# Multi-layer network forward pass: gated linear, sparse and mixed attention, PEER

A Trainium2 kernel in Tile, and a series of changes to it. Each change is traced through the code, then its result is given.

Activations are split into high and low float32r parts, and `mm3` adds three products per block into PSUM tiles from `ps()`, a pool of eight slots of [128, 512] fp32. In `nsa` the generator `heads` pipelines sixteen heads: `scores(h)` makes masked exponentials on ScalarE, `turned` transposes them on TensorE, `values` multiplies by V, and `outs(f)` writes block f of `oh` and `ol`. For h below 16 one iteration has two yields, so the paired `step()` calls complete iteration h in outer iteration h, heads 0 to 3 being interleaved with the last queries. `Residual.step` projects one weight unit u, reading blocks `k` = 2u and 2u + 1 of `oh` and `ol` into two PSUM tiles held until `finish`. Dependencies follow the order in which the code reads and writes a tile, and a slot is reused once the last reader of its old tile is done.

## The inputs

The reference program's inputs, by name, type and shape:

~~~text
x: float32 [1, 256, 1024]
norm_mix: float32 [2, 1024]
norm_ffn: float32 [2, 1024]
gla_w_in: float32 [1, 1024, 3088]
gla_w_alpha_up: float32 [1, 16, 512]
gla_b_alpha: float32 [1, 512]
gla_norm: float32 [1, 4, 256]
gla_w_o: float32 [1, 1024, 1024]
kv_norm: float32 [1024]
nsa_w_kv: float32 [1024, 1536]
cmp_pe_k: float32 [32, 64]
cmp_pe_v: float32 [32, 64]
cmp_k_w1: float32 [2048, 256]
cmp_k_w2: float32 [256, 64]
cmp_v_w1: float32 [2048, 256]
cmp_v_w2: float32 [256, 64]
nsa_w_in: float32 [1, 1024, 1072]
nsa_w_o: float32 [1, 1024, 1024]
ffn_w_up: float32 [2, 1024, 5632]
ffn_conv_w: float32 [2, 3, 5632]
ffn_conv_b: float32 [2, 5632]
ffn_w_down: float32 [2, 2816, 1024]
norm_final: float32 [1024]
meta_tokens_2: float32 [16, 1024]
norm_mix_2: float32 [1, 1024]
w_in_2: float32 [1, 1024, 3600]
conv_qk_2: float32 [1, 4, 1024]
b_igate_2: float32 [1, 4]
b_fgate_m_2: float32 [1, 4]
m_out_norm_2: float32 [1, 512]
b_fgate_f_2: float32 [1, 8]
f_q_norm_2: float32 [1, 64]
f_k_norm_2: float32 [1, 64]
w_out_2: float32 [1, 1024, 1024]
norm_ffn_2: float32 [1, 1024]
peer_query_2: float32 [1, 1024, 2048]
peer_sub_keys_2: float32 [1, 8, 2, 128, 128]
peer_u_2: float32 [1, 16384, 1024]
peer_v_2: float32 [1, 16384, 1024]
~~~

## The kernel

This version passes the check below. Parts that the changes do not touch are left out, as marked.

~~~python
from contextlib import ExitStack
import concourse.bass as bass
import concourse.tile as tile
from concourse import mybir
F32 = mybir.dt.float32
F32R = mybir.dt.float32r
BF = mybir.dt.bfloat16
I32 = mybir.dt.int32
U32 = mybir.dt.uint32
AF = mybir.ActivationFunctionType
ALU = mybir.AluOpType
AX = mybir.AxisListType.X
PSUM = bass.MemoryType.PSUM
D = 1024
KT = 8
T = 256
NMETA = 16
L2 = T + NMETA
FF = 2816
NF = FF // 128
EPS = 1e-6
NEG = -1e30
class Pack:
    def __init__(self):
        self.parts, self.at, self.n = [], {}, 0
    def add(self, name, a):
        import numpy as np
        a = np.asarray(a, dtype=np.float32).reshape(128, -1)
        self.at[name] = (self.n, self.n + a.shape[1])
        self.n += a.shape[1]
        self.parts.append(a)
    def array(self):
        import numpy as np
        return np.ascontiguousarray(np.concatenate(self.parts, axis=1))
GAINS = ("mix0", "gla", "ffn0", "kv", "mix1", "ffn1", "fin", "mix2", "ffn2")
GLA_LEVELS = (64, 32, 16, 8, 4, 2, 1)
MASKED = (16, 8, 4, 2, 1)
def prep(inp):
# ... lines 39 to 41 left out
    def cols(v):
        return v.reshape(-1, 128).T
    def wunits(w):
        k, f = w.shape
        return np.ascontiguousarray(w.reshape(k // 128, 128, f // 128, 128).transpose(2, 1, 0, 3)).reshape(f // 128, 128, k)
    def tunits(w):
        k, f = w.shape
        return np.ascontiguousarray(w.reshape(k // 256, 2, 128, f // 512, 512).transpose(3, 0, 2, 1, 4)).reshape(f // 512 * (k // 256), 128, 1024)
    A = {}
# ... lines 51 to 64 left out
    PG = Pack()
# ... lines 66 to 83 left out
    PN = Pack()
# ... lines 85 to 87 left out
    PN.add("cos", np.tile(np.cos(ang), (4, 1)))
    PN.add("sin", np.tile(np.sin(ang), (4, 1)))
# ... lines 90 to 119 left out
    PM = Pack()
# ... lines 121 to 142 left out
class Net:
    RAW, SPL = 4, 4
    TT = ((0, 128), (128, 128))
    TM = ((0, NMETA), (NMETA, 128), (NMETA + 128, 128))
    def __init__(self, tc, A, at, stack):
# ... lines 148 to 156 left out
        self.pp = stack.enter_context(tc.tile_pool(name="ps", bufs=8, space=PSUM))
# ... lines 158 to 163 left out
    def pool(self, name, stack=None, side=None):
        return (stack or self.es).enter_context(self.tc.tile_pool(name=name, bufs=1, side=side, reuse_waits="tile"))
    def t(self, pool, shape, dt=F32, tag=None, bufs=None):
# ... lines 167 to 172 left out
        return pool.tile(shape, dt, name=f"{tag or 'v'}_{self.k}", **kw)
    def ps(self):
        self.k += 1
        return self.pp.tile([128, 512], F32, name=f"ps_{self.k}", tag="ps")
    def consts(self, name, pool):
        n = self.A[name].shape[1]
        t = self.t(pool, [128, n])
        self.nc.scalar.dma_start(t, self.A[name])
        self.ctiles[name] = t
    def cc(self, what, src="c0"):
        a, b = self.at[src][what]
        return self.ctiles[src][:, a:b]
    def tick(self, n=1):
        for _ in range(n):
            while self.bg:
                try:
                    next(self.bg[0])
                    break
                except StopIteration:
                    self.bg.pop(0)
    def drain(self):
        while self.bg:
            self.tick()
# ... lines 196 to 204 left out
    def split(self, hi, lo, src):
        self.nc.scalar.activation(hi, src, AF.Copy)
        self.nc.vector.tensor_sub(lo, src, hi.bitcast(F32))
    def mm3(self, o, lh, ll, rh, rl, first, last):
        nc = self.nc
        nc.tensor.matmul(o, lh, rh, start=first, stop=False)
        nc.tensor.matmul(o, lh, rl, start=False, stop=False)
        nc.tensor.matmul(o, ll, rh, start=False, stop=last)
    def unit_w(self, ap, xh, xl, n, o):
        hi, lo = self.unit(ap)
        for k in range(KT):
            s = slice(k * 128, (k + 1) * 128)
            self.mm3(o, hi[:, s], lo[:, s], xh[:, k, :n], xl[:, k, :n], k == 0, k == KT - 1)
# ... lines 218 to 239 left out
    def root(self, pool, v, n, scale):
        r = self.t(pool, [128, n])
        self.nc.gpsimd.tensor_scalar(r, v, scale, EPS, op0=ALU.mult, op1=ALU.add)
        self.nc.gpsimd.tensor_tensor(r, r, self.neg[:, :n], op=ALU.pow)
        return r
# ... lines 245 to 266 left out
    def close_right(self):
        self.right.close()
    def xt(self, pool=None, n=T, tag="xt"):
        return [self.t(pool or self.ap, [128, KT, n], F32R, tag=tag + c, bufs=1) for c in "hl"]
    def turn_half(self, xn, hi, lo, k, at):
        p = self.ps()
        for j in range(4):
            self.nc.tensor.transpose(p[:, j * 128:(j + 1) * 128], xn[:, j * 128:(j + 1) * 128], self.ident)
        src = p.rearrange("p (k t) -> p k t", k=4)
        self.split(hi[:, k:k + 4, at:at + 128], lo[:, k:k + 4, at:at + 128], src)
    class Norm:
        def __init__(self, net, x, dests, at=0):
            self.n, self.x, self.dests, self.at = net, x, dests, at
            self.src = x
            self.ss = net.t(net.rp, [128, 4])
            self.xn = {}
        def half(self, t, g):
            return self.x[:, t, g * 512:(g + 1) * 512]
        def square(self, ss, t, g, x):
            sq = self.n.t(self.n.rp, [128, 512], BF, tag="sq", bufs=1)
            self.n.nc.vector.scalar_tensor_tensor(sq, x, 1.0 / D, x, op0=ALU.mult, op1=ALU.mult, accum_out=ss[:, 2 * t + g:2 * t + g + 1])
        def stat(self, t, g):
            self.square(self.ss, t, g, self.half(t, g))
        def pow(self, v):
            r = self.n.t(self.n.rp, [128, 1], tag="nr", bufs=4)
            self.n.nc.gpsimd.tensor_tensor(r, v, self.n.neg[:, 0:1], op=ALU.pow)
            return r
        def root(self, t):
            v = self.n.t(self.n.rp, [128, 1], tag="nv", bufs=4)
            self.n.nc.gpsimd.tensor_scalar(v, self.ss[:, 2 * t:2 * t + 1], self.ss[:, 2 * t + 1:2 * t + 2], EPS, op0=ALU.add, op1=ALU.add)
            return self.pow(v)
        def scale(self, t, i):
            for g in range(2):
                c = slice(g * 512, (g + 1) * 512)
                xn = self.xn[t, g, i] = self.n.t(self.n.rp, [128, 512], tag="xn", bufs=3)
                self.n.nc.vector.scalar_tensor_tensor(xn, self.src[:, t, c], self.rs[t], self.n.gains[self.dests[i][0]][:, c],
                                                      op0=ALU.mult, op1=ALU.mult)
        rs = {}
        def start(self, t):
            self.rs = {**self.rs, t: self.root(t)}
            self.scale(t, 0)
        def turn(self, t, g, i=0):
            _, hi, lo = self.dests[i]
            self.n.turn_half(self.xn[t, g, i], hi, lo, 4 * g, self.at + t * 128)
# ... lines 311 to 318 left out
        def __init__(self, net, x, dests, at):
            super().__init__(net, x, dests, at)
            self.s2 = net.t(net.rp, [128, 4])
            self.src = net.t(net.rp, [128, 2, D])
        def square(self, ss, t, g, x):
            sq = self.n.t(self.n.rp, [128, 512], BF, tag="sq", bufs=1)
            self.n.nc.scalar.activation(sq, x, AF.Square, scale=1.0 / 32.0, accum_out=ss[:, 2 * t + g:2 * t + g + 1])
        def stat(self, t, g):
            c = slice(g * 512, (g + 1) * 512)
            self.n.nc.vector.tensor_mul(self.src[:, t, c], self.half(t, g), self.n.gains["fin"][:, c])
            self.square(self.ss, t, g, self.half(t, g))
            self.square(self.s2, t, g, self.src[:, t, c])
# ... lines 331 to 339 left out
        def start(self, t):
            super().start(t)
            self.n.nc.scalar.activation(self.x[:, t], self.src[:, t], AF.Copy, scale=self.r)
    def add_half(self, nrm, t, g, p):
        h = nrm.half(t, g)
        self.nc.vector.tensor_add(h, p, h)
        nrm.stat(t, g)
    class Residual:
        def __init__(self, net, units, xh, xl):
            self.n, self.units, self.xh, self.xl = net, units, xh, xl
            self.ps = None
            self.done = 0
        def prod(self, ps, t, u, un):
            hi, lo = un
            for j in range(2):
                k, s = 2 * u + j, slice(512 * j, 512 * j + 512)
                a = slice(t * 128, t * 128 + 128)
                self.n.mm3(ps[t], self.xh[:, k, a], self.xl[:, k, a], hi[:, s], lo[:, s], k == 0, k == KT - 1)
        def step(self):
            if not self.ps:
                self.ps = [self.n.ps() for _ in range(2)]
            un = self.n.unit(self.units[self.done])
            for t in range(2):
                self.prod(self.ps, t, self.done, un)
            self.done += 1
        def finish(self, nrm, fill=None):
            n = self.n
            while self.done < 4:
                self.step()
                n.tick()
            for t in range(2):
# ... lines 371 to 391 left out
        def prod(i):
            a = slice(tt[i][0], tt[i][0] + 128)
            for u in range(4):
                for j in range(2):
                    k, s = 2 * u + j, slice(512 * j, 512 * j + 512)
                    self.mm3(ps[i], xh[:, k, a], xl[:, k, a], un[u][0][:, s], un[u][1][:, s], k == 0, k == KT - 1)
        for i in range(len(tt) - 1):
            prod(i)
        def rest():
            prod(len(tt) - 1)
            return ps
# ... lines 403 to 419 left out
    def gla(self):
        nc = self.nc
        with ExitStack() as es:
# ... lines 423 to 439 left out
            E = {}
# ... lines 441 to 443 left out
            def view(a, m):
                return a.rearrange("p (n u m) -> p n u m", u=2, m=m)
# ... lines 446 to 577 left out
    def ffn(self, l, after, lead):
        nc = self.nc
        with ExitStack() as es:
# ... lines 581 to 603 left out
            def prod(f, t, g):
                hi, lo = un[f]
                s, w = slice(t * 128, t * 128 + 128), slice(512 * g, 512 * g + 512)
                self.mm3(ps[t][g], gh[:, f, s], gl[:, f, s], hi[:, w], lo[:, w], f == 0, f == NF - 1)
            un = {}
            LAST = 4
# ... lines 610 to 641 left out
    def load_w1(self, i):
        if i < 8:
            n, i = "kv"[i // 4], i % 4
            w = self.w1[n, i] = self.t(self.rp, [128, 4, 256])
            self.nc.sync.dma_start(w, self.A[f"cw1{n}"][:, 4 * i:4 * i + 4])
    def before_nsa(self):
        self.open_right(["kv", "mix1"])
        self.consts("cn", self.kp)
        self.kh, self.kl = self.xt(self.rp, tag="kt")
        self.w1 = {}
        return lambda: self.Norm(self, self.x, [("kv", self.kh, self.kl), ("mix1", self.xh, self.xl)])
    def nsa(self):
        nc = self.nc
        cn = lambda n: self.cc(n, "cn")
        with ExitStack() as es:
# ... lines 657 to 677 left out
                nc.tensor.matmul(p, cn("rot"), raw.rearrange("p j t -> p (j t)"), start=True, stop=True)
                u = self.t(sp, [128, 2, T], tag="rp", bufs=1)
                nc.vector.tensor_mul(u, p.rearrange("p (j t) -> p j t", j=2), cn("sin")[:, None, :].to_broadcast([128, 2, T]))
                nc.gpsimd.tensor_mul(dst, raw, cn("cos")[:, None, :].to_broadcast([128, 2, T]))
                nc.vector.tensor_add(dst, dst, u)
            def rope_later(*a):
                yield
                rope(*a)
                yield
            xs = {}
            def spread(n, raw):
                yield
                xx = xs[n] = [self.t(sp, [128, 520]) for i in range(2)]
                nc.gpsimd.memset(xx[1][:, 512:], 0.0)
                for e in range(2):
                    p = self.ps()
                    nc.tensor.matmul(p, cn(f"dup{e}"), raw.rearrange("p j t -> p (j t)"), start=True, stop=True)
                    src = p.rearrange("p (j b s u) -> p j b s u", j=2, b=16, u=2)
                    for par in range(2):
                        r = slice(64 * par, 64 * par + 64)
                        for i in range(2):
                            nc.vector.tensor_add(xx[i][:, :512].rearrange("p (j e b s) -> p j e b s", j=2, e=2, s=8)[r, :, e],
                                                 src[r, :, :, :, par],
                                                 cn(f"pe{n}")[r, 8 * i:8 * i + 8][:, None, None, :].to_broadcast([64, 2, 16, 8]))
                yield
            def compress(n):
                xx = xs[n]
                ph = self.ps()
                for jj in range(16):
                    src = xx[jj // 8].rearrange("p (n s) -> p n s", s=8)[:, jj // 8:jj // 8 + 64, jj % 8]
                    for u in range(2):
                        mm(ph[:, u * 64:(u + 1) * 64], w1[n, jj // 4][:, jj % 4, u * 128:(u + 1) * 128], src, jj == u == 0, jj == 15)
                    if jj % 4 == 3:
                        yield
                gT = self.t(sp, [128, 2, 64], tag="geT", bufs=1)
                nc.scalar.activation(gT.rearrange("p u n -> p (u n)"), ph[:, :128], AF.Gelu_apprx_tanh)
                yield
                p = self.ps()
                if n == "k":
                    for u in range(2):
                        nc.tensor.matmul(p[:, :64], cn("w2k")[:, u * 128:(u + 1) * 128], gT[:, u], start=u == 0, stop=u == 1)
                    for par in range(2):
                        r = slice(64 * par, 64 * par + 64)
                        nc.vector.tensor_copy(kc[r, :, par, :15], p[r, :64].rearrange("p (j u n) -> p j u n", j=2, u=2)[:, :, par, :15])
                    yield
                    return
                for h in range(4):
                    for u in range(2):
                        nc.tensor.matmul(p[:15, h * 64:(h + 1) * 64], gT[:, u, h * 16:h * 16 + 15], cn("w2v")[:, u * 64:(u + 1) * 64],
                                         start=u == 0, stop=u == 1)
                nc.vector.tensor_copy(vc[:15], p[:15, :256])
                yield
                p = self.ps()
                nc.tensor.matmul(p[:, :256], cn("rep")[:16], vc, start=True, stop=True)
                for j in range(2):
                    nc.vector.tensor_mul(vblk[:, 4 * j:4 * j + 4],
                                         p[:, j * 128:(j + 1) * 128].rearrange("p (u d) -> p u d", u=2)[:, None].to_broadcast([128, 4, 2, 64]),
                                         cn("blk").rearrange("p (g u) -> p g u", u=2)[:, :, :, None].to_broadcast([128, 4, 2, 64]))
                yield
            def evac_kv(i, p):
                raw = self.t(sp, [128, 2, T], tag="kraw", bufs=2)
                nc.scalar.activation(raw.rearrange("p j t -> p (j t)"), p, AF.Copy)
                self.bg.insert(0, spread("kv"[i], raw) if i < 2 else rope_later(kT[:, i - 2], raw))
                if i < 2:
                    self.bg.append(compress("kv"[i]))
            ps = self.rest()
            for t in range(2):
                nc.scalar.activation(vs[:, t], ps[t], AF.Copy)
            sec = self.nrm.second()
            self.bg.append(sec)
            self.gemm_w(self.A["kv_a"], kh, kl, T, evac_kv, per=2, ticks=2)
            for _ in sec:
                pass
            p = self.ps()
            self.unit_w(self.A["nsa_q"][0], xh, xl, T, p[:, :T])
            def gates(p):
                e = self.t(sp, [48, T])
                nc.scalar.activation(e, p[:48, :T], AF.Exp, scale=-1.0)
                yield
                p = self.ps()
                for t in range(2):
                    nc.tensor.transpose(p[:, t * 48:(t + 1) * 48], e[:, t * 128:(t + 1) * 128], self.ident[:48, :48])
                gf = gt.rearrange("p t c -> p (t c)")
                nc.vector.tensor_scalar(gf, p[:, :96], 1.0, None, op0=ALU.add)
                nc.vector.reciprocal(gf, gf)
                yield
            self.bg.append(gates(p))
            def comp(j):
                pc = [self.ps() for _ in range(2)]
                ct = self.t(sp, [128, T], tag="ct", bufs=1)
                for i in range(2):
                    for g in range(2):
                        f = 2 * i + g
                        nc.tensor.matmul(pc[i][32 * f:32 * f + 32, :T], kc[:, j].rearrange("p u n -> p (u n)"), qT[:, 4 * j + f],
                                         start=True, stop=True, tile_position=(0, 32 * f))
                    a = slice(64 * i, 64 * i + 64)
                    nc.scalar.activation(ct[a], pc[i][a, :T], AF.Copy)
                yield
                p = self.ps()
                for t in range(2):
                    nc.tensor.transpose(p[:, t * 128:(t + 1) * 128], ct[:, t * 128:(t + 1) * 128], self.ident)
                sc = self.t(sp, [128, 2, 8, 16], tag="csc", bufs=1)
                full = [128, 2, 8, 16]
                m = self.t(sp, [128, 16], tag="cm", bufs=1)
                flat = sc.rearrange("p t h n -> p (t h) n")
                mk = lambda n: cn(n).rearrange("p (t n) -> p t n", t=2)[:, :, None].to_broadcast(full)
                mb = m[:, :, None].to_broadcast([128, 16, 16])
                nc.vector.tensor_add(sc, p[:, :256].rearrange("p (t h n) -> p t h n", t=2, h=8), mk("cmask"))
                nc.vector.tensor_reduce(m, flat, axis=AX, op=ALU.max)
                nc.vector.tensor_sub(flat, flat, mb)
                nc.scalar.activation(sc, sc, AF.Exp)
                yield
                nc.vector.tensor_mul(sc, sc, mk("cones"))
                nc.vector.tensor_reduce(m, flat, axis=AX, op=ALU.add)
                nc.vector.tensor_scalar(m, m, 1e-30, None, op0=ALU.max)
                nc.vector.reciprocal(m, m)
                m3 = m.rearrange("p (t h) -> p t h", t=2)
                nc.vector.tensor_mul(m3, m3, gt[:, :, 8 * j:8 * j + 8])
                nc.vector.tensor_mul(flat, flat, mb)
                yield
                p = self.ps()
                for t in range(2):
                    nc.tensor.transpose(p[:, t * 128:(t + 1) * 128], sc[:, t].rearrange("p h n -> p (h n)"), self.ident)
                nc.scalar.activation(pcT[:, j], p[:, :T], AF.Copy)
                yield
            S, SC, PT, PO, P0 = {}, {}, {}, {}, {}
            def scores(h):
                f, par = divmod(h, 2)
                j = f // 4
                r = slice(64 * par, 64 * par + 64)
                b1, b0 = self.ps(), self.ps()
                for br in range(2):
                    mm(b1[:, br * 256:(br + 1) * 256], qr[r, f, 128:], kT[r, br, j], br == 0)
                mm(b1.rearrange("p (u k) -> p u k", u=2)[:, :, 128:], bid, bcm[:, None, :].to_broadcast([128, 2, 128]), last=True)
                for br in range(2):
                    mm(b0[:, br * 128:(br + 1) * 128], qr[r, f, :128], kT[r, br, j, :128], br == 0)
                mm(b0[:, :256], bid, bcm[:, None, :].to_broadcast([128, 2, 128]), last=True)
                m = self.t(s2, [128, 2, 2], tag="sm", bufs=3)
                if par == 0:
                    SC[f] = self.t(s2, [128, 2, 2, 2], tag="ssum", bufs=3)
                s = SC[f]
                pr = {}
                for t, b, n in ((1, b1, 256), (0, b0, 128)):
                    bv = b[:, :2 * n].rearrange("p (u k) -> p u k", u=2)
                    nc.vector.tensor_reduce(m[:, t], bv, axis=AX, op=ALU.max)
                    nc.vector.tensor_scalar(m[:, t], m[:, t], -1.0, None, op0=ALU.mult)
                    q = pr[t] = self.t(s2, [128, 2, n], tag=f"p{t}", bufs=3)
                    for br in range(2):
                        nc.scalar.activation(q[:, br], bv[:, br], AF.Exp, bias=m[:, t, br:br + 1], accum_out=s[:, t, br, par:par + 1])
                S[h] = pr
                if par:
                    nc.vector.reciprocal(s, s)
                    nc.vector.tensor_mul(s, s, gt[:, :, 16:48].rearrange("p t (b f h) -> p t b f h", b=2, h=2)[:, :, :, f])
            def turned(h):
                f, par = divmod(h, 2)
                pr = S.pop(h)
                p1 = self.ps()
                for c in range(2):
                    for br in range(2):
                        nc.tensor.transpose(p1[:, (2 * c + br) * 128:(2 * c + br + 1) * 128], pr[1][:, br, c * 128:(c + 1) * 128], self.ident)
                if par == 0:
                    P0[f] = self.ps()
                p0 = P0[f]
                for br in range(2):
                    nc.tensor.transpose(p0[:, (2 * par + br) * 128:(2 * par + br + 1) * 128], pr[0][:, br], self.ident)
                t1 = PT[h] = self.t(s2, [128, 2, 2, 128], tag="pt1", bufs=3)
                nc.scalar.activation(t1.rearrange("p c u k -> p (c u k)"), p1, AF.Copy)
                if par:
                    t0 = PT[f, 0] = self.t(s2, [128, 2, 2, 128], tag="pt0", bufs=2)
                    nc.vector.tensor_copy(t0.rearrange("p h u k -> p (h u k)"), p0)
            def values(f):
                j = f // 4
                po = self.ps().rearrange("p (t u h d) -> p t u h d", t=2, u=2, h=2)
                t0 = PT.pop((f, 0))
                for par in range(2):
                    t1 = PT.pop(2 * f + par)
                    hk = 2 * j + par
                    for br in range(2):
                        c = slice(br * 256 + hk * 64, br * 256 + hk * 64 + 64)
                        mm(po[:, 1, br, par], t1[:, 0, br], vs[:, 0, c], par == br == 0)
                        mm(po[:, 1, br, par], t1[:, 1, br], vs[:, 1, c])
                        mm(po[:, 0, br, par], t0[:, par, br], vs[:, 0, c], last=True)
                u = self.t(s2, [128, 2, 2, 2, 64], tag="ou", bufs=2)
                fl = lambda a: a.rearrange("p t u h d -> p (t u h) d")
                nc.vector.tensor_mul(fl(u), fl(po), SC.pop(f).rearrange("p t u h -> p (t u h)")[:, :, None].to_broadcast([128, 8, 64]))
                o = PO[f] = self.t(s2, [128, 2, 128], tag="os", bufs=2)
                nc.gpsimd.tensor_add(o.rearrange("p t (h d) -> p t h d", h=2), u[:, :, 0], u[:, :, 1])
            def outs(f):
                o = PO.pop(f)
                p = self.ps()[:, :T]
                mm(p, vblk[:, f].rearrange("p u d -> p (u d)"), pcT[:, f // 4], True)
                for t in range(2):
                    mm(p[:, t * 128:(t + 1) * 128], o[:, t], self.ident, last=True)
                self.split(oh[:, f], ol[:, f], p)
            def heads():
                LA = 1
                for h in range(16 + 2 * LA + 3):
                    if h < 16:
                        scores(h)
                        yield
                    i = h - LA
                    if 0 <= i < 16:
                        turned(i)
                    i = h - LA - 2
                    if 0 <= i < 16 and i % 2 == 0:
                        values(i // 2)
                    i = h - LA - 4
                    if 0 <= i < 16 and i % 2 == 0:
                        outs(i // 2)
                    yield
            qu = self.A["nsa_q"][1:]
            qp = {}
            def query(f):
                i, j = divmod(f, 2)
                if j == 0:
                    qp[i] = self.ps()
                self.unit_w(qu[f], xh, xl, T, qp[i][:, j * T:(j + 1) * T])
                if j:
                    q = qT[:, 2 * i:2 * i + 2]
                    nc.scalar.activation(q.rearrange("p j t -> p (j t)"), qp.pop(i), AF.Copy, scale=0.125)
            def ropes(i):
                rope(qr[:, 2 * i:2 * i + 2], qT[:, 2 * i:2 * i + 2])
            for f in range(4):
                query(f)
                self.tick()
                if f == 2:
                    ropes(0)
            self.drain()
            self.close_right()
            self.open_right(["ffn1"])
            s2 = self.pool("nsa2", es)
            oh, ol = self.xt(s2)
            res = self.Residual(self, self.A["nsa_o"], oh, ol)
            c0, c1 = comp(0), comp(1)
            self.bg += [c0, c1]
            hg = heads()
            step = lambda: next(hg, None)
            query(4)
            ropes(1)
            self.tick()
            step()
            step()
            query(5)
            self.tick()
            step()
            step()
            self.tick()
            query(6)
            ropes(2)
            self.tick()
            step()
            step()
            query(7)
            self.tick()
            step()
            step()
            ropes(3)
            for h in range(4, 16):
                self.tick()
                step()
                step()
                if h in (8, 12, 15):
                    res.step()
            for _ in hg:
                pass
            nrm = self.Norm(self, self.x, [("ffn1", self.xh, self.xl)])
            res.finish(nrm)
    def before_mix2(self):
        nc = self.nc
        self.open_right(["fin", "mix2"])
        meta = self.t(self.rp, [NMETA, D])
        nc.scalar.dma_start(meta, self.A["meta"])
        def make():
            ss = self.t(self.rp, [NMETA, 1])
            sq = self.t(self.rp, [NMETA, D])
            nc.scalar.activation(sq, meta, AF.Square, accum_out=ss)
            r = self.rstd(self.rp, ss, 1, 1.0 / D)
            nc.vector.scalar_tensor_tensor(sq, meta, r, self.gains["mix2"][:NMETA], op0=ALU.mult, op1=ALU.mult)
            p = self.ps()
            for k in range(KT):
                nc.tensor.transpose(p[:, k * NMETA:(k + 1) * NMETA], sq[:, k * 128:(k + 1) * 128], self.ident[:NMETA, :NMETA])
            self.split(self.xh[:, :, :NMETA], self.xl[:, :, :NMETA], p[:, :KT * NMETA].rearrange("p (k t) -> p k t", k=KT))
            return self.Norm2(self, self.x, [("mix2", self.xh, self.xl)], NMETA)
        return make
    def mix2(self):
        nc = self.nc
        cm = lambda n: self.cc(n, "cm")
        with ExitStack() as es:
            sp = self.pool("mix2", es)
            self.consts("cm", sp)
            bcm = self.t(sp, [128, 128], BF)
            bid = self.t(sp, [128, 128], BF)
            nc.gpsimd.tensor_copy(bcm, cm("causal"))
            nc.gpsimd.tensor_copy(bid, self.ident)
            sel = self.t(sp, [128, 12], F32R)
            nc.vector.tensor_copy(sel, cm("sel"))
            gqk = self.t(sp, [128, 1])
            nc.vector.scalar_tensor_tensor(gqk, cm("g_q"), 0.125, cm("g_k"), op0=ALU.mult, op1=ALU.mult)
            xh, xl = self.xh, self.xl
            TM = self.TM
            G = self.t(sp, [128, L2])
            Gh = self.t(sp, [128, L2], F32R)
            Gl = self.t(sp, [128, L2], F32R)
            gT = self.t(sp, [128, 3, 128])
            ones = self.t(sp, [128, L2])
            nc.gpsimd.memset(ones, 1.0)
            fkT = self.t(sp, [128, 4, L2])
            fqT = self.t(sp, [128, 4, T])
            fv = self.t(sp, [128, 3, 512])
            mT = self.t(sp, [128, 8, L2])
            mv = self.t(sp, [128, 3, 4, 129])
            so = self.t(sp, [128, 2, 512])
            nc.gpsimd.memset(mv[:, :, :, 128:129], 1.0)
            yh, yl = self.xt(sp)
            E = [self.t(sp, [128, 4, T]) for _ in range(3)]
            STEPS = ((NMETA, 0), (128, 0), (128, 128))
            def gates(p):
                zb = self.t(sp, [128, L2])
                e = self.t(sp, [128, L2])
                nc.scalar.activation(zb, p[:, :L2], AF.Identity, bias=cm("bias"))
                nc.scalar.activation(e, zb, AF.Abs)
                nc.scalar.activation(e, e, AF.Exp, scale=-1.0)
                nc.scalar.activation(e, e, AF.Ln, bias=1.0)
                nc.vector.scalar_tensor_tensor(e, zb, 0.0, e, op0=ALU.min, op1=ALU.subtract)
                nc.vector.tensor_tensor_scan(G, ones, e, 0.0, op0=ALU.mult, op1=ALU.add)
                b0 = self.t(sp, [4, L2])
                nc.vector.tensor_copy(b0, G[32:36])
                nc.vector.tensor_sub(G[0:4], zb[0:4], b0)
                nc.vector.tensor_tensor_scan(b0, ones[0:4], G[0:4], 0.0, op0=ALU.mult, op1=ALU.max)
                nc.vector.tensor_copy(G[96:100], b0)
                self.split(Gh, Gl, G)
                for _ in range(4):
                    yield
                p = self.ps()
                for i, (a, n) in enumerate(TM):
                    nc.tensor.transpose(p[:n, i * 128:(i + 1) * 128], G[:, a:a + n], self.ident)
                nc.vector.tensor_copy(gT[:, 1:], p[:, 128:384].rearrange("p (i c) -> p i c", i=2))
                nc.vector.tensor_copy(gT[:NMETA, 0], p[:NMETA, 0:128])
                yield
                for h2 in range(2):
                    p = self.ps()
                    for j in range(2):
                        h = 2 * h2 + j
                        sl = sel[:, 8 + h:9 + h].to_broadcast([128, 128])
                        o = p[:, j * T:(j + 1) * T]
                        nc.tensor.matmul(o, sl, Gh[:, NMETA:], start=True, stop=False)
                        nc.tensor.matmul(o, sl, Gl[:, NMETA:], start=False, stop=True)
                        for i, (rows, c0) in enumerate(STEPS):
                            nc.vector.tensor_scalar(E[i][:rows, h, c0:], o[:rows, c0:], gT[:rows, i, h:h + 1], 0.0,
                                                    op0=ALU.subtract, op1=ALU.max)
                    yield
            def weights():
                for i, (rows, c0) in enumerate(STEPS):
                    e = E[i][:rows, :, c0:]
                    nc.scalar.activation(e, e, AF.Exp, scale=-1.0)
                    if i:
                        d = E[i][:, :, c0:c0 + 128]
                        nc.gpsimd.tensor_mul(d, d, cm("upper")[:, None, :].to_broadcast([128, 4, 128]))
                yield
                for h in range(4):
                    p, pm = self.ps(), self.ps()
                    q = mT[:, h, NMETA:]
                    nc.tensor.matmul(pm[:NMETA, :T], mT[:, 4 + h, :NMETA], q, start=True, stop=True)
                    nc.tensor.matmul(p[:, :T], mT[:, 4 + h, NMETA:NMETA + 128], q, start=True, stop=True)
                    nc.tensor.matmul(p[:, T:T + 128], mT[:, 4 + h, NMETA + 128:], q[:, 128:], start=True, stop=True)
                    for (rows, c0), e, src in zip(STEPS, E, (pm[:NMETA, :T], p[:, :T], p[:, T:T + 128])):
                        e = e[:rows, h, c0:]
                        nc.vector.scalar_tensor_tensor(e, src, 128.0 ** -0.5, e, op0=ALU.mult, op1=ALU.mult)
                    yield
            cq = cm("cqk").rearrange("p (f j) -> p f j", j=4)
            def evac_w(i, p):
                if i == 0:
                    self.bg.append(gates(p))
                    return
                i -= 1
                w = cq[:, i]
                o = self.t(sp, [128, L2], tag="cv", bufs=2)
                s = p[:, :L2]
                nc.scalar.activation(o, s, AF.Copy, scale=w[:, 3:4])
                for j in (2, 1, 0):
                    d = 3 - j
                    nc.vector.scalar_tensor_tensor(o[:, d:], s[:, :L2 - d], w[:, j:j + 1], o[:, d:], op0=ALU.mult, op1=ALU.add)
                nc.scalar.activation(mT[:, i], o, AF.Silu)
            def head_norm(ps, tt, dst, gain):
                n = len(tt)
                ss = self.t(sp, [128, n, 8])
                for i, p in enumerate(ps):
                    sq = self.t(sp, [128, 512], tag="fsq", bufs=2)
                    nc.scalar.activation(sq, p, AF.Square)
                    nc.vector.tensor_reduce(ss[:, i], sq.rearrange("p (h d) -> p h d", h=8), axis=AX, op=ALU.add)
                r = self.rstd(sp, ss.rearrange("p i h -> p (i h)"), 8 * n, 1.0 / 64)
                fs = []
                for i, p in enumerate(ps):
                    f = self.t(sp, [128, 8, 64], tag="fn", bufs=3)
                    nc.vector.tensor_mul(f, p.rearrange("p (h d) -> p h d", h=8),
                                         r[:, 8 * i:8 * i + 8][:, :, None].to_broadcast([128, 8, 64]))
                    fs.append(f)
                yield
                o = 0
                for f, (a, m) in zip(fs, tt):
                    q = self.ps()
                    for j in range(4):
                        nc.tensor.transpose(q[:, j * 128:j * 128 + m], f[:m, 2 * j:2 * j + 2].rearrange("p h d -> p (h d)"),
                                            self.ident[:m, :m])
                    src = q.rearrange("p (j t) -> p j t", j=4)[:, :, :m]
                    if gain is None:
                        nc.scalar.activation(dst[:, :, o:o + m], src, AF.Copy)
                    else:
                        nc.scalar.activation(dst[:, :, o:o + m], src, AF.Copy, scale=gain)
                    o += m
                yield
            mm = lambda o, l, rr, first=False, last=False: nc.tensor.matmul(o, l, rr, start=first, stop=last, skip_group_check=True)
            FP, FT, FO = {}, {}, {}
            def fox(h):
                f, par = divmod(h, 2)
                r = slice(64 * par, 64 * par + 64)
                b = self.ps()
                o1, o0 = b[:, :L2], b[:, L2:L2 + 144]
                mm(o1, fqT[r, f, 128:], fkT[r, f], True)
                mm(o0, fqT[r, f, :128], fkT[r, f, :144])
                sl = sel[:, h:h + 1].to_broadcast([128, 128])
                for gg in (Gh, Gl):
                    mm(o1, sl, gg)
                    mm(o0, sl, gg[:, :144])
                mm(o1[:, 144:], bid, bcm)
                mm(o0[:, 16:], bid, bcm, last=True)
                m = self.t(sp, [128, 2], tag="fm", bufs=3)
                s = self.t(sp, [128, 2], tag="fs", bufs=3)
                nc.vector.tensor_reduce(m[:, 1:], o1, axis=AX, op=ALU.max)
                nc.vector.tensor_reduce(m[:, :1], o0, axis=AX, op=ALU.max)
                nc.vector.tensor_scalar(m, m, -1.0, None, op0=ALU.mult)
                pp = self.t(sp, [128, 416], tag="fp", bufs=3)
                for t, (u, w) in enumerate(((L2, 144), (0, L2))):
                    nc.scalar.activation(pp[:, u:u + w], b[:, u:u + w], AF.Exp, bias=m[:, t:t + 1], accum_out=s[:, t:t + 1])
                nc.vector.reciprocal(s, s)
                for t, (u, w) in enumerate(((L2, 144), (0, L2))):
                    nc.vector.tensor_scalar(pp[:, u:u + w], pp[:, u:u + w], s[:, t:t + 1], None, op0=ALU.mult)
                FP[h] = pp
            def fox_t(h):
                pp = FP.pop(h)
                q, q2 = self.ps(), self.ps()
                nc.tensor.transpose(q2[:NMETA, 0:128], pp[:, L2:L2 + 16], self.ident)
                nc.tensor.transpose(q2[:NMETA, 128:256], pp[:, 0:16], self.ident)
                nc.tensor.transpose(q[:, 0:128], pp[:, L2 + 16:], self.ident)
                nc.tensor.transpose(q[:, 128:256], pp[:, 16:144], self.ident)
                nc.tensor.transpose(q[:, 256:384], pp[:, 144:L2], self.ident)
                pt = self.t(sp, [128, 384], tag="fpt", bufs=3)
                pm = self.t(sp, [NMETA, 256], tag="fpm", bufs=3)
                nc.scalar.activation(pt, q[:, :384], AF.Copy)
                nc.vector.tensor_copy(pm, q2[:NMETA, :256])
                FT[h] = pt, pm
            def fox_v(h):
                f, par = divmod(h, 2)
                pt, pm = FT.pop(h)
                if par == 0:
                    FO[f] = self.ps()
                po = FO[f]
                r = slice(64 * par, 64 * par + 64)
# ... lines 1136 to 1195 left out
            def evac_fv(g, ps):
                for i in range(3):
                    nc.scalar.activation(fv[:, i], ps[i], AF.Copy)
            def evac_mv(g, ps):
                for i in range(3):
                    nc.scalar.activation(mv[:, i, :, :128], ps[i].rearrange("p (h d) -> p h d", h=4), AF.Copy)
            def evac_mo(g, ps):
                for i in range(2):
                    nc.scalar.activation(so[:, i], ps[i], AF.Exp, scale=-1.0)
                    nc.vector.tensor_scalar(so[:, i], so[:, i], 1.0, None, op0=ALU.add)
                    nc.vector.reciprocal(so[:, i], so[:, i])
# ... lines 1207 to 1218 left out
            self.open_right(["ffn2"])
            res = self.Residual(self, self.A["m_o"], yh, yl)
            fx = foxes()
            for i, _ in enumerate(fx):
                self.tick()
                if i in (2, 5, 7, 9):
                    res.step()
            self.drain()
            nrm = self.Norm(self, self.x, [("ffn2", self.xh, self.xl)])
            res.finish(nrm)
    def peer(self, out):
        nc = self.nc
        NB = 16
        x, xh, xl = self.x, self.xh, self.xl
        with ExitStack() as es:
# ... lines 1234 to 1240 left out
            H = {}
            def hq(q):
                if q not in H:
                    H[q] = self.t(hb if q == 2 else hp, [128, 32, T], tag="H", bufs=1 if q == 2 else 2)
                return H[q]
# ... lines 1246 to 1253 left out
            VL = 4
            def v_prod(c, un, w, t, g):
                s, d = slice(t * 128, t * 128 + 128), slice(512 * g, 512 * g + 512)
                self.mm3(ys[t, g], w[0][:, s], w[1][:, s], un[0][:, d], un[1][:, d], c == 0, c == 127)
# ... lines 1258 to 1266 left out
            def v_chunk(c):
                un, w = v_load(c)
                for t in range(2):
                    for g in range(2):
                        v_prod(c, un, w, t, g)
            def gates_batch(half, b, op):
# ... lines 1273 to 1276 left out
                B = self.t(op, [128, 128, NB], BF, tag="B", bufs=1)
# ... lines 1278 to 1414 left out
            U = lambda a, b: [lambda c=c: u_pair(c) for c in range(a, b)]
            V = lambda a, b: [lambda c=c: v_chunk(c) for c in range(a, b)]
# ... lines 1417 to 1443 left out
def kernel(**inputs):
# ... lines 1445 to 1450 left out
    A = {k[3:]: nc.dram_tensor(k, v.shape, mybir.dt.from_np(v.dtype), kind="ExternalInput").ap() for k, v in arrays.items()}
    out = nc.dram_tensor("out_x", (T, D), F32, kind="ExternalOutput").ap()
# ... lines 1453 to 1457 left out
~~~

## The check

Each version is built for the chip and then run in the instruction-level simulator with its race detector on. The run must end, and the outputs must be finite and agree with the reference within bounds. A version can fail by a data race (a PSUM bank conflict among them), a semaphore race, a deadlock, NaN or inf, wrong values, a read of memory that it has not written, or a refusal by the build. The simulator fills memory that was never written with NaN and refuses most reads of bytes that still belong to an earlier tile. Tile gives a tile its slot at its first write; tiles of one tag take their slots in the order in which the code first writes them, while other ready work may be reordered; a deadlock over slots is found when the kernel is built.

## Change 1, to the kernel above

~~~diff
--- before.py
+++ after.py
@@ -870,7 +870,7 @@
                     mm(p[:, t * 128:(t + 1) * 128], o[:, t], self.ident, last=True)
                 self.split(oh[:, f], ol[:, f], p)
             def heads():
-                LA = 1
+                LA = 2
                 for h in range(16 + 2 * LA + 3):
                     if h < 16:
                         scores(h)
@@ -936,8 +936,6 @@
                 self.tick()
                 step()
                 step()
-                if h in (8, 12, 15):
-                    res.step()
             for _ in hg:
                 pass
             nrm = self.Norm(self, self.x, [("ffn1", self.xh, self.xl)])
~~~

The change raises the lookahead `LA` in `heads` from 1 to 2 and removes the three `res.step()` calls from the head loop, leaving the output projection to `res.finish(nrm)`. Two things are to be checked: whether the three slots each of tags `p0` and `p1` cover every head between `scores` and `turned`, and whether `res.finish` runs all four units in order with `oh` and `ol` complete.

`scores(h)` first writes its two tiles `q`, tags `p1` and `p0` with `bufs=3`, in the `AF.Exp` activations, and the transposes in `turned(h)` are their last readers. Iteration h now calls `scores(h)` and then `turned(h - 2)`. When `scores(3)` asks for a fourth tile of each tag, `turned(0)` already stands before it in the code. Only heads h, h - 1 and h - 2 are ever outstanding, so three slots hold them without waiting on later code. Tag `ssum` also fits: `values(f)` runs at h = 2f + 4, ahead of `SC[f + 3]` in `scores(2f + 6)`.

`outs(f)` runs when `h - LA - 4` equals 2f, at h = 2f + 6, which is 6 for f = 0 and 20 for f = 7. The loop is `range(23)`, and `for _ in hg:` exhausts it, so all eight calls of `self.split(oh[:, f], ol[:, f], p)` precede `res.finish(nrm)`. There `done` is 0, and `while self.done < 4:` runs u = 0 to 3. `k` climbs from 0 to 7, with `first` at `k == 0` and `last` at `k == KT - 1`, over complete blocks.

Verdict: it passes the check.

Result: the version passed the check.

## Change 2, to the kernel above

~~~diff
--- before.py
+++ after.py
@@ -884,6 +884,8 @@
                     i = h - LA - 4
                     if 0 <= i < 16 and i % 2 == 0:
                         outs(i // 2)
+                        if i in (2, 6, 10):
+                            res.step()
                     yield
             qu = self.A["nsa_q"][1:]
             qp = {}
@@ -936,8 +938,6 @@
                 self.tick()
                 step()
                 step()
-                if h in (8, 12, 15):
-                    res.step()
             for _ in hg:
                 pass
             nrm = self.Norm(self, self.x, [("ffn1", self.xh, self.xl)])
~~~

The change moves the three early `res.step()` calls from the outer head loop into `heads`, right after the `outs` calls at `i` equal to 2, 6 and 10. Two things are to be checked: whether each `res.step()` reads only blocks of `oh` and `ol` that `outs` has already written, and whether the eight `ps` slots suffice while `res.ps` holds two from the first step on.

Unit u of `step` reads blocks `k, s = 2 * u + j, ...`, so the first three units read blocks 0 and 1, 2 and 3, 4 and 5. The new call stands after `outs(i // 2)` in the same branch. At `i` = 2, 6 and 10 the block just written is 1, 3 and 5, and `outs` goes through f in ascending order. Both blocks of each unit are therefore split into `oh` and `ol` earlier in the code. `res` is bound before `hg = heads()` is advanced, and `finish` takes the fourth unit after `for _ in hg:`.

`res.ps` holds two tiles from iteration 7 on. `P0[f]` holds one from `turned(2f)` to the `nc.vector.tensor_copy` in `turned(2f + 1)`, one iteration later. `scores` uses `b1` and `b0`, `turned` one `p1`, `values` one `po` and `outs` one `p`, each read inside the same function. In code order the peak is 2 + 1 + 2 = 5, in `scores`, and none of these readers waits for later code: with `LA` at 1, only two heads share three `p0` and `p1` slots. Eight suffice.

Verdict: it passes the check.

Result: the version passed the check.

## Change 3, on top of change 2

~~~diff
--- before.py
+++ after.py
@@ -870,7 +870,7 @@
                     mm(p[:, t * 128:(t + 1) * 128], o[:, t], self.ident, last=True)
                 self.split(oh[:, f], ol[:, f], p)
             def heads():
-                LA = 1
+                LA = 3
                 for h in range(16 + 2 * LA + 3):
                     if h < 16:
                         scores(h)
~~~

The change raises `LA` in `heads` from 1 to 3, so `turned`, `values` and `outs`, with the `res.step()` calls tied to `outs`, trail `scores` by two more heads. Two things are to be checked: whether `scores(h)` can obtain a slot among three of `p0` and `p1` with `turned(h - 3)` later in the code, and whether the `ps` slots, two held by `res.ps`, let those transposes proceed.

The `AF.Exp` in `scores(h)` writes tags `p1` and `p0`, three slots each, and `turned(h - 3)` follows it in the code. From h = 3 on all three slots hold heads h - 3 to h - 1, so the exponential waits. A slot comes free when the transposes of `turned(h - 3)` have read `pr[1]` and `pr[0]`. They run on TensorE, need no result of `scores(h)`, and nothing stands between them and its matmuls. They are ready work and may pass the waiting activation.

Those transposes need PSUM tiles, first written in code order after `b1` and `b0`. The stalled head keeps those two, and `res.ps` keeps two from h = 9. For an even head `turned` wants `p1` and a new `P0[f]`; for an odd one `P0[f]` is held and `p1` is wanted. Either way the sum is 6 of 8, and the remaining earlier tiles have readers that precede `scores(h)`. The transposes proceed and the slots return. Tag `ssum` fits as well: `values(f)` runs at h = 2f + 5, ahead of `SC[f + 3]` in `scores(2f + 6)`.

`outs(1)`, `outs(3)` and `outs(5)` fall at h = 9, 13 and 17 of `range(25)`, each just ahead of its `res.step()`.

Verdict: it passes the check.

Result: the version passed the check.

## Change 4, on top of change 3

~~~diff
--- before.py
+++ after.py
@@ -870,7 +870,7 @@
                     mm(p[:, t * 128:(t + 1) * 128], o[:, t], self.ident, last=True)
                 self.split(oh[:, f], ol[:, f], p)
             def heads():
-                LA = 3
+                LA = 2
                 for h in range(16 + 2 * LA + 3):
                     if h < 16:
                         scores(h)
~~~

The change lowers `LA` in `heads` from 3 to 2, so `turned`, `values` and `outs` follow `scores` one head sooner, with `res.step()` still called after `outs`. Two things are to be checked: whether the three `ssum` slots last from `scores` until `values` pops `SC[f]`, and whether the three slots each of `p0` and `p1` last from `scores` until `turned` has read them.

`SC[f]` takes an `ssum` slot at its first `accum_out` in `scores(2f)`, and `values(f)` pops it when `h - LA - 2` equals 2f, at h = 2f + 4. `SC[f + 1]` is first written at h = 2f + 2 and `SC[f + 2]` at h = 2f + 4, just ahead of `values(f)` in that iteration. `SC[f + 3]` follows at h = 2f + 6, two iterations after the pop. No more than three tiles are live, so `bufs=3` covers them in code order.

`scores(h)` writes the `p1` and `p0` tiles of head h, and `turned(h - 2)` comes later in that iteration. At the write, heads h - 1 and h - 2 are still unread, which makes three tiles per tag. The next tile belongs to `scores(h + 1)`, after the transposes of head h - 2, so the exponentials never wait on later code.

`outs(f)` runs at h = 2f + 6. The three `res.step()` calls follow `outs(1)`, `outs(3)` and `outs(5)` at h = 8, 12 and 16 of `range(23)`, and read blocks 0 to 5 in pairs that are already split into `oh` and `ol`.

Verdict: it passes the check.

Result: the version passed the check.

## Change 5, on top of change 1

~~~diff
--- before.py
+++ after.py
@@ -870,7 +870,7 @@
                     mm(p[:, t * 128:(t + 1) * 128], o[:, t], self.ident, last=True)
                 self.split(oh[:, f], ol[:, f], p)
             def heads():
-                LA = 2
+                LA = 3
                 for h in range(16 + 2 * LA + 3):
                     if h < 16:
                         scores(h)
~~~

The change raises `LA` in `heads` from 2 to 3, with all four projection units still left to `res.finish(nrm)`. Two things are to be checked: whether the fourth `p0` and `p1` tiles, first written in `scores(h)` ahead of `turned(h - 3)` in the code, can get one of three slots, and whether the longer loop range still reaches `outs` for every `f` before `res.finish` reads `oh`.

At h = 3 heads 0, 1 and 2 fill the three slots of `p1` and of `p0`, and `scores(3)` stands before `turned(0)`. Its matmuls into `b1` and `b0` and its `nc.vector.tensor_reduce` need no such slot; its `AF.Exp` waits on ScalarE, and the `reciprocal` that reads `s` waits behind it. `turned(0)` begins with TensorE transposes that read finished tiles and need PSUM slots. `b1` and `b0` hold two, `p1` and `P0[0]` take two more, and no `res.ps` exists yet, so four of eight are taken. For an odd head `P0[f]` is held already and only `p1` is added, again four. The transposes therefore run ahead of the waiting exponential, and each later head repeats this count. Tag `ssum` fits too: `values(f)` runs at h = 2f + 5, ahead of `SC[f + 3]` in `scores(2f + 6)`.

`outs(f)` runs when `h - LA - 4` equals 2f, at h = 2f + 7: 7 for f = 0 and 21 for f = 7. The bound `16 + 2 * LA + 3` is 25, so h reaches 24. Outer iterations cover h up to 15, and `for _ in hg:` runs 16 to 24. All eight blocks of `oh` and `ol` are written before `while self.done < 4:` reads blocks 0 to 7.

Verdict: it passes the check.

Result: the version passed the check.

## Change 6, on top of change 5

~~~diff
--- before.py
+++ after.py
@@ -936,6 +936,8 @@
                 self.tick()
                 step()
                 step()
+                if h in (9, 13, 15):
+                    res.step()
             for _ in hg:
                 pass
             nrm = self.Norm(self, self.x, [("ffn1", self.xh, self.xl)])
~~~

The change adds three `res.step()` calls to the outer head loop, at `h` equal to 9, 13 and 15, ahead of `res.finish(nrm)`, with `LA` at 3. Two things are to be checked: whether the eight `ps` slots suffice for the remaining heads while `res.ps` holds two, and whether `outs` has written both `oh` and `ol` blocks that each `res.step()` reads by the time it is called.

From outer `h` = 9 on `res.ps` holds two PSUM tiles. A `scores(h)` whose exponential waits for a `p1` slot keeps `b1` and `b0`, and `turned(h - 3)` occupies `p1` and `P0[f]`. That is six of eight, so the transposes that free the slots can run.

`outs(f)` runs at `i` = 2f with `i = h - LA - 4`, that is at h = 2f + 7: blocks 0 to 5 fall at 7, 9, 11, 13, 15 and 17. Two `step()` calls per outer iteration complete iteration h of `heads`. The call at 9 reads blocks 0 and 1, and the call at 13 reads blocks 2 and 3, all written. The call at 15 has `done` = 2 and reads `k` = 4 and 5.

`outs(4)` has just run, but `outs(5)` comes only in `for _ in hg:`. With t = 0 and j = 1, the first matmul of `mm3` takes `self.xh[:, 5, a]`, a block of `oh` that nothing has written; it still carries whatever bytes lay there before. No dependency delays this read, since the write follows it in the code. On a chip those stale bytes would enter the sum.

Verdict: it reads memory that it has not written, or goes out of bounds.

Result: the version read memory that it had not written, or went out of bounds.

~~~text
RuntimeError: Attempt to read data for sbuf tensor xth_629_4011 (id: 524) accessed memory that's potentially conflicting with
  - v_80_492 (line 173, 
~~~
